# A change to a kernel

A Trainium2 kernel in Tile. Each change is traced through the code before it is run; then its result is given, and at the end why.

## The inputs

From the reference program:

~~~python
D_MODEL = 1024
BATCH = 1
SEQ = 512
DEPTH = 1
CHUNK = 64
Q_BLOCK = 128
EPS = 1e-6
D_MIX = D_MODEL
M_HEADS = 4
M_WIDTH = D_MIX // 2
M_HEAD_DIM = M_WIDTH // M_HEADS
CONV_WIDTH = 4
A_HEADS = 4
A_WIDTH = D_MIX - M_WIDTH
A_HEAD_DIM = A_WIDTH // A_HEADS
A_QK_DIM = A_HEAD_DIM // 2
IN_SIZES = (2 * M_WIDTH, M_WIDTH, M_WIDTH, M_HEADS, M_HEADS, A_WIDTH, A_WIDTH, A_WIDTH)
IN_COLS = sum(IN_SIZES)
IN_SPLITS = tuple(int(s) for s in np.cumsum(IN_SIZES)[:-1])
N_GROUPS = 4
EXPERTS_PER_GROUP = 8
N_EXPERTS = N_GROUPS * EXPERTS_PER_GROUP
TOP_K = 2
D_EXPERT = D_MODEL // 2
MOE_BLOCK = 256
PLE_DIM = 256
MIX_WIDTH = D_MODEL
POOL_WIDTH = MIX_WIDTH // 2
POOL_WINDOWS = (2, 4, 8, 16)
N_POOL_GROUPS = len(POOL_WINDOWS)
POOL_GROUP = POOL_WIDTH // N_POOL_GROUPS
HEAD_DIM = 64
ATTN_WIDTH = MIX_WIDTH - POOL_WIDTH
N_Q_HEADS = ATTN_WIDTH // HEAD_DIM
N_KV_HEADS = 2
GQA_GROUP = N_Q_HEADS // N_KV_HEADS
KV_WIDTH = N_KV_HEADS * HEAD_DIM
WINDOW = 128
BLOCK = 128
def setup_inputs(seed=0):
    out = dict(first_inputs(seed))
    for name, value in second_inputs(seed + 1).items():
        if name != "x":
            out[name + "_2"] = value
    return out
def setup_inputs(seed=0):
    import zlib
    import numpy as np
    out = dict(_drawn_inputs(seed))
    spreads = {}
    factors = {'norm1_w': 2.843,
     'b_igate': 64.0,
     'conv_b': 4.494,
     'm_norm_w': 3.349,
     'q_norm_w': 5.755,
     'k_norm_w': 4.75,
     'lambda_q1': 5.272,
     'a_norm_w': 3.881,
     'norm2_w': 3.847,
     'b_group': 6.177,
     'b_expert': 4.472,
     'attn_sinks_2': 200.0,
     'ln1_b_2': 2.889,
     'ln2_b_2': 3.154,
     'b_ple_gate_2': 8.0}
    for name, (base, spread) in spreads.items():
        noise = np.random.default_rng([zlib.crc32(name.encode()), seed]).standard_normal(out[name].shape)
        drawn = base * np.exp(spread * noise) if base else spread * noise
        out[name] = __import__('jax').numpy.asarray(drawn.astype(out[name].dtype))
    for name, factor in factors.items():
        out[name] = (out[name] * factor).astype(out[name].dtype)
    return out
~~~

## The kernel

This version passes the check below. Parts that the changes do not touch are left out, as marked.

~~~python
# ... lines 1 to 5 stand in the diff
from concourse._compat import with_exitstack
F32 = mybir.dt.float32
F32R = mybir.dt.float32r
BF16 = mybir.dt.bfloat16
I32 = mybir.dt.int32
U32 = mybir.dt.uint32
AF = mybir.ActivationFunctionType
ALU = mybir.AluOpType
AX = mybir.AxisListType
PSUM = bass.MemoryType.PSUM
S, D = 512, 1024
NT = 4
# ... lines 18 to 23 left out
def hybrid_moe_block(ctx: ExitStack, tc: tile.TileContext, A, out):
    nc = tc.nc
    V, P, T, G = nc.vector, nc.scalar, nc.tensor, nc.gpsimd
    def bcast(ap, n, offset=0):
        return bass.AP(tensor=ap.tensor, offset=ap.offset + offset, ap=[[0, 128], [1, n]])
    const = ctx.enter_context(tc.tile_pool(name="const", bufs=1))
    small = ctx.enter_context(tc.tile_pool(name="small", bufs=4))
    big = ctx.enter_context(tc.tile_pool(name="big", bufs=3))
    psp = ctx.enter_context(tc.tile_pool(name="psp", bufs=2, space=PSUM))
    slots = ctx.enter_context(tc.tile_pool(name="slots", bufs=1, side="right"))
    NSLOT = 11
    RO = (10, 0, 1, 13, 14, 11, 12, 2, 4, 3, 5, 6, 7, 8, 9)
    def slot(i, dt=F32):
        if i >= 13:
            return mp.tile([128, 2048], dt, name=f"slot{i}", tag="zz" if i == 13 else "yy", bufs=1)
        if i >= NSLOT:
            return prt.tile([128, 2048], dt, name=f"slot{i}", tag=f"s{i}", bufs=1)
        return slots.tile([128, 2048 if 6 <= i < 10 else WB], dt, name=f"slot{i}", tag=f"s{i}")
    cur = {"raw": (0, 1), "hi": (2, 3), "lo": (4, 5), "n": 0}
    NPS = {"mm": 3, "sc": 2, "pt": 2, "po": 1}
    def bank(tag, shape=(128, 512)):
        return psp.tile(list(shape), F32, name=f"ps_{tag}", tag=tag, bufs=NPS[tag])
    def big_tile(shape, dt, name):
        return big.tile(shape, dt, name=name, tag="b16", bufs=3)
    def wload(parts, nk, n):
# ... lines 49 to 51 left out
        for src, c, *ks in parts:
            if ks:
                nc.sync.dma_start(rv[:, ks[0]:ks[1]], src)
            else:
                nc.sync.dma_start(rv[:, :, o:o + c], src)
                o += c
        return rv
    def wsplit(rv, nk, n, by_head=False, dst=None, eng=None):
# ... lines 60 to 63 left out
        for h in range(2):
# ... lines 65 to 69 left out
            P.activation(h_, r_, AF.Copy)
            (eng or V).tensor_tensor(l_, r_, h_.bitcast(F32), op=ALU.subtract)
        return hv, lv
    def wblock(parts, nk=8, n=256, **kw):
        return wsplit(wload(parts, nk, n), nk, n, **kw)
    def mm3(ps, lh, ll, rh, rl, first=True, last=True):
        seq = list(zip(lh, rh)) + list(zip(lh, rl)) + list(zip(ll, rh))
        for i, (a, b) in enumerate(seq):
            T.matmul(ps, a, b, start=first and i == 0, stop=last and i == len(seq) - 1)
    def rsqrt(dst, xh, n):
        t = small.tile([128, n], I32, name=f"rsi{n}")
        V.tensor_scalar(t, xh.bitcast(I32), 1, None, op0=ALU.logical_shift_right)
# ... lines 82 to 84 left out
        for it in range(3):
# ... lines 86 to 90 left out
            V.scalar_tensor_tensor(dst if it == 2 else y, a, 1.5, y, op0=ALU.subtract, op1=ALU.mult, reverse0=True)
    def run_all(*gens):
        gens = [iter(g) for g in gens]
        while gens:
            gens = [g for g in gens if next(g, StopIteration) is not StopIteration]
    x_in = A["x"].rearrange("o (t p) d -> p (o t) d", p=128)
    w_in = A["w_in"].rearrange("o (k p) n -> p (o k) n", p=128)
    es1 = ExitStack()
    pA = es1.enter_context(tc.tile_pool(name="pA", bufs=1))
    esx = ExitStack()
    px = esx.enter_context(tc.tile_pool(name="px", bufs=2))
    xts = []
    n1 = px.tile([1, D], F32, name="n1", bufs=1)
    nc.scalar.dma_start(n1, A["norm1_w"])
    def wi(c0, n):
        return [(w_in[:, :, c0:c0 + n], n)]
    C_MV, C_MO, C_G, C_AQ, C_AK, C_AV = 1024, 1536, 2048, 2056, 2568, 3080
    for t in range(NT):
        xt = px.tile([128, D], F32, name="xt", bufs=4)
# ... lines 110 to 116 left out
    ones = const.tile([128, 128], F32)
    V.memset(ones, 1.0)
    warm = bank("po")
    for _ in range(N_WARM):
        T.matmul(warm[:, :128], ones, ones, start=True, stop=True)
    n1row = [bank("sc"), bank("sc")]
    for j in range(2):
        T.matmul(n1row[j], ones[0:1], n1[:, 512 * j:512 * j + 512], start=True, stop=True)
    jp = pA.tile([128, 128], I32)
    G.iota(jp, pattern=[[1, 128]], base=0, channel_multiplier=-1)
    ident = const.tile([128, 128], F32)
    V.tensor_scalar(ident, jp, 0.0, None, op0=ALU.is_equal)
# ... lines 129 to 136 left out
    def turn(src, t, dh, dl, nch=8, c0=0):
        for j in range(0, nch, 4):
            pt = bank("pt", (128, 4, 128))
            for c in range(4):
                T.transpose(pt[:, c], src[:, (j + c) * 128:(j + c + 1) * 128], ident)
            ts = slice(t * 128, (t + 1) * 128)
            P.activation(dh[:, c0 + j:c0 + j + 4, ts], pt, AF.Copy)
            V.tensor_tensor(dl[:, c0 + j:c0 + j + 4, ts], pt, dh.bitcast(F32)[:, c0 + j:c0 + j + 4, ts], op=ALU.subtract)
    for t in range(NT):
        xn = px.tile([128, D], F32, name="xn", bufs=4)
        ss = small.tile([128, 1], F32, name="ss")
        P.activation(xn, xts[t], AF.Square, accum_out=ss)
        rs = small.tile([128, 1], F32, name="rs")
        rsqrt(rs, half_ms(ss, D, EPS), 1)
# ... lines 151 to 157 left out
    wk = es1.enter_context(tc.tile_pool(name="wk", bufs=2, reuse_waits="tile"))
    tri_incl = pA.tile([128, 128], F32)
    V.tensor_scalar(tri_incl, jp, 0.0, None, op0=ALU.is_ge)
    tri_strict = const.tile([128, 128], F32)
    V.tensor_scalar(tri_strict, jp, 0.0, None, op0=ALU.is_gt)
# ... lines 163 to 188 left out
    for i, nm in enumerate(("lambda_q1", "lambda_k1", "lambda_q2", "lambda_k2")):
# ... lines 190 to 193 left out
    def tok_proj(w, t, ncol, c0=0):
        hi, lo = w
        ps = bank("mm")
        ts = slice(t * 128, (t + 1) * 128)
        mm3(ps[:, :ncol], [hTh[:, k, ts] for k in range(8)], [hTl[:, k, ts] for k in range(8)],
            [hi[:, k, c0:c0 + ncol] for k in range(8)], [lo[:, k, c0:c0 + ncol] for k in range(8)])
        return ps
    def feat_proj(w, c0):
        hi, lo = w
        ps = bank("mm")
        mm3(ps, [hi[:, k, c0:c0 + 128] for k in range(8)], [lo[:, k, c0:c0 + 128] for k in range(8)],
# ... lines 205 to 222 left out
    def qk_units(c0, b, is_k, blk=None):
        blk = blk or wblock(wi(c0 + 256 * b, 256))
        qn = []
        for t in range(NT):
# ... lines 227 to 230 left out
            P.activation(q, ps[:, :256].rearrange("p (g d) -> p g d", g=4), AF.Copy)
# ... lines 232 to 240 left out
        for h in range(2):
            hd = 2 * b + h
            pt = bank("pt", (128, 4, 128))
# ... lines 244 to 253 left out
    def copy_units(c0, b, dst):
        blk = wblock(wi(c0 + 256 * b, 256), eng=G)
        for t in range(NT):
            ps = tok_proj(blk, t, 256)
            dst(t, b, ps[:, :256])
            yield
    def av_dst(t, b, ps):
        P.activation(av[:, t, 256 * b:256 * b + 256], ps, AF.Copy)
    def mv_dst(t, b, ps):
        P.activation(mv1[:, t, 2 * b:2 * b + 2, :128], ps.rearrange("p (h d) -> p h d", h=2), AF.Copy)
    def mo_units(b):
        n = 256 if b == 0 else 264
        blk = wblock(wi(C_MO + 256 * b, n), n=n)
        for t in range(NT):
            ps = tok_proj(blk, t, n)
            th = wk.tile([128, 256], F32, name="sq")
            P.activation(th, ps[:, :256], AF.Tanh, scale=0.5)
# ... lines 271 to 273 left out
            yield
    def diff_units(h):
        po = bank("po", (128, NT, 128))
        r0s = small.tile([128, NT], F32, name="r0s")
        for t in range(NT):
# ... lines 279 to 283 left out
            scs = [bank("sc"), bank("sc")]
            for c in range(2):
                cs = slice(64 * c, 64 * c + 64)
                T.matmul(scs[c][:, :L], aqT[h][cs, ts], akT[h][cs, :L], start=True, stop=True)
            for c in range(2):
                sc = scs[c]
                V.memset(sc[0:64, L - 64:L], -BIG)
                V.tensor_reduce(nm[:, c:c + 1], sc[:, :L], axis=AX.X, op=ALU.max, negate=True)
                pc = wk.tile([128, S], F32, name=f"p{c}")
                P.activation(pc[:, :L], sc[:, :L], AF.Exp, bias=nm[:, c:c + 1], accum_out=sm[:, c:c + 1])
                p.append(pc)
            yield
# ... lines 296 to 301 left out
            pt = bank("pt", (128, 4, 128))
            for j in range(t + 1):
                T.transpose(pt[:, j], p[0][:, j * 128:(j + 1) * 128], ident)
            aT = wk.tile([128, 4, 128], F32, name="aT")
            P.activation(aT[:, :t + 1], pt[:, :t + 1], AF.Copy)
            for j in range(t + 1):
                T.matmul(po[:, t], aT[:, j], av[:, j, h * 128:(h + 1) * 128], start=j == 0, stop=j == t)
        norm_turn(po, r0s, anc, EPS, 4 + h)
        yield
    def norm_turn(o, f, wcol, eps, chunk):
        ss = small.tile([128, NT], F32, name="qss")
        for t in range(NT):
            sq = wk.tile([128, 128], F32, name="nsq", bufs=1)
            P.activation(sq, o[:, t], AF.Square, scale=f[:, t:t + 1] if f is not None else 1.0, accum_out=ss[:, t:t + 1])
# ... lines 316 to 321 left out
        pt = bank("pt", (128, 4, 128))
        on = wk.tile([128, NT, 128], F32, name="on", bufs=1)
        for t in range(NT):
            P.activation(on[:, t], o[:, t], AF.Copy, scale=rs[:, t:t + 1])
            T.transpose(pt[:, t], on[:, t], ident)
        ptf = pt.rearrange("p a b -> p (a b)")
        hmTh[chunk] = hm_slab(chunk, 0)
        hmTl[chunk] = hm_slab(chunk, 1)
        P.activation(hmTh[chunk], ptf, AF.Copy, scale=wcol)
        V.scalar_tensor_tensor(hmTl[chunk], ptf, wcol, hmTh[chunk].bitcast(F32), op0=ALU.mult, op1=ALU.subtract)
# ... lines 332 to 334 left out
    def gates():
# ... lines 336 to 339 left out
        P.activation(gt[:, 1], gt[:, 0], AF.Exp, scale=-1.0)
        P.activation(gt[:, 2], gt[:, 1], AF.Ln, bias=1.0)
        V.tensor_scalar(gt[:, 3], gf, 0.0, None, op0=ALU.min)
        V.tensor_tensor(gt[:, 3], gt[:, 3], gt[:, 2], op=ALU.subtract)
        pF = bank("sc", (128, NT, 4))
        T.matmul(pF, tri_incl, gt[:, 3], start=True, stop=False, skip_group_check=True)
        for j in range(NT - 1):
            T.matmul(pF[:, j + 1:], ones, gt[:, 3, j:j + 1].to_broadcast([128, NT - 1 - j, 4]),
                     start=False, stop=j == NT - 2, skip_group_check=True)
        V.tensor_tensor(gcol, gi, pF, op=ALU.subtract)
        V.tensor_copy(gt[:, 4], pF)
        pg = bank("sc", (4, 512))
        for t in range(NT):
            T.transpose(pg[:, t * 128:(t + 1) * 128], gcol[:, t], ident)
# ... lines 354 to 356 left out
        V.tensor_tensor_scan(Mrow, grow, grow, 0.0, op0=ALU.max, op1=ALU.max)
# ... lines 358 to 360 left out
        pM = bank("sc", (128, NT, 4))
        for t in range(NT):
            T.transpose(pM[:, t], Mrow[:, t * 128:(t + 1) * 128], ident[:4, :4])
        V.tensor_tensor(gt[:, 5], gt[:, 4], pM, op=ALU.add)
        P.activation(em, gt[:, 5], AF.Exp, scale=-1.0)
    mqk = {}
    def mlstm_proj_units(h):
        blk = wblock([(w_in[:, :, h * 128:(h + 1) * 128], 128), (w_in[:, :, 512 + h * 128:512 + (h + 1) * 128], 128)])
        for i in range(2):
# ... lines 370 to 372 left out
            P.activation(y, ps, AF.Identity, bias=col("conv_b", ch), scale=col("conv_w", 3 * 8 + ch))
# ... lines 374 to 378 left out
            P.activation(th, y, AF.Tanh, scale=0.5)
            V.scalar_tensor_tensor(y, th, 1.0, y, op0=ALU.add, op1=ALU.mult)
            mqk[h, i] = y
            yield
    def mlstm_units(h):
# ... lines 384 to 390 left out
        for j in range(NT):
            n = S - 128 * j
            d = wk.tile([128, n], F32, name=f"D{j}", bufs=1)
# ... lines 394 to 396 left out
            ps = bank("sc")
            T.matmul(ps[:, :n], k[:, 128 * j:128 * (j + 1)], q[:, 128 * j:], start=True, stop=True)
            V.scalar_tensor_tensor(d, ps[:, :n], 0.25 * 128.0 ** -0.5, d, op0=ALU.mult, op1=ALU.mult)
            PT.append(d)
            yield
        o = wk.tile([128, NT, 128], F32, name="oh")
        for t in range(NT):
            pn = bank("pt", (128, 129))
            for j in range(t + 1):
                T.matmul(pn, PT[j][:, (t - j) * 128:(t - j + 1) * 128], mv1[:, j, h], start=j == 0, stop=j == t)
# ... lines 407 to 413 left out
            if t % 2:
                yield
        norm_turn(o, None, col("m_norm_w"), 4 * EPS, h)
        yield
    aq0 = qk_units(C_AQ, 0, False, blk0)
    next(aq0)
    pc0 = bank("pt")
    T.transpose(pc0[:, :r], vrow[:r], ident[:r, :r])
# ... lines 422 to 424 left out
    for _ in range(3):
        next(aq0)
    ak0 = qk_units(C_AK, 0, True, wsplit(raw1, 8, 256, eng=G))
    next(ak0), next(ak0), next(ak0)
    for _ in aq0:
        pass
    next(ak0)
    av0 = copy_units(C_AV, 0, av_dst)
    next(av0), next(av0), next(av0)
# ... lines 434 to 445 left out
    V.scalar_tensor_tensor(neglam, lx[:, 1:2], LAMBDA_INIT, lx[:, 0:1], op0=ALU.subtract, op1=ALU.subtract)
# ... lines 447 to 460 left out
    x1 = big_tile([128, NT, D], F32, "x1")
    def wo_tile(w, ws, ks, t, c0, n):
        ps = bank("mm")
        ts = slice(t * 128, (t + 1) * 128)
        mm3(ps[:, :n], [hmTh[k][:, ts] for k in ks], [hmTl[k][:, ts] for k in ks],
            [w[0][:, i, ws:ws + n] for i in range(len(ks))], [w[1][:, i, ws:ws + n] for i in range(len(ks))])
        xs = x1[:, t, c0:c0 + n]
        V.tensor_tensor(xs, ps[:, :n], xs, op=ALU.add)
    def woA_units():
        for b in range(4):
            w = wblock([(w_out[:, 4:8, 256 * b:256 * b + 256], 256, 0, 4), (w_out[:, 0:2, 256 * b:256 * b + 256], 256, 4, 6)],
                       nk=6, n=256)
            for t in range(NT):
                wo_tile(w, 0, (4, 5, 6, 7, 0, 1), t, 256 * b, 256)
                yield
    run_all(mlstm_units(2), mlstm_proj_units(3))
    G.dma_start(x1, x_in)
    run_all(mlstm_units(3), woA_units())
    woB = wblock([(w_out[:, 2:4], D)], nk=2, n=D)
    es1.close()
    wg_d = A["w_gate"].rearrange("o e (p k) n -> (o e) p k n", p=128)
# ... lines 482 to 488 stand in the diff
    for s in [s for g in GROUPS for s in g]:
        set_start[s] = len(chunk_src)
        for m in range(3):
            for kh in range(2):
# ... lines 493 to 509 stand in the diff
    ring_used = [0]
# ... lines 511 to 524 stand in the diff
    es3 = ExitStack()
    mp = es3.enter_context(tc.tile_pool(name="mp", bufs=2, reuse_waits="tile"))
    h2l = big_tile([128, NT, D], F32R, "h2l")
    h2h = big_tile([128, NT, D], F32R, "h2h")
    def x_tile():
        return mp.tile([128, 2048], F32, name="xT", tag="xT", bufs=1)
    wr = prt.tile([128, 8, 36], F32, name="wr")
    G.dma_start(wr[:, :, 0:4], A["w_group"].rearrange("o (k p) n -> p (o k) n", p=128))
    G.dma_start(wr[:, :, 4:36], A["w_expert"].rearrange("o (k p) n -> p (o k) n", p=128))
    n2p = prt.tile([128, 8], F32, name="n2p")
    G.dma_start(n2p, A["norm2_w"].rearrange("o (p k) -> p (o k)", p=128))
    rb = prt.tile([128, 36], F32, name="rb")
    G.dma_start(rb[:, 0:4], bcast(A["b_group"], 4))
    G.dma_start(rb[:, 4:36], bcast(A["b_expert"], 32))
    pin = prt.tile([128, NT, 256], F32, name="pin")
    G.dma_start(pin, A["p_2"].rearrange("a b (t p) c -> p (a b t) c", p=128))
    praw = prt.tile([128, 2, D], F32, name="praw")
    G.dma_start(praw, A["w_ple_2"].rearrange("o (k p) n -> p (o k) n", p=128))
    for k in range(8):
        V.tensor_scalar(wr[:, k], wr[:, k], col("norm2_w", k), None, op0=ALU.mult)
    xi = x_tile().bitcast(I32)
    ioti = xi[:, :256]
# ... lines 547 to 552 stand in the diff
    G.tensor_copy(iog, iogi)
    lg = prt.tile([128, NT, 40], F32, name="lg")
    G.memset(lg, -3.0e38)
    g8 = prt.tile([128, NT, 8], F32, name="g8")
    e8 = prt.tile([128, NT, 8], F32, name="e8")
    ef = prt.tile([128, NT, 2], F32, name="ef")
    oh = prt.tile([128, NT, 2, 32], F32, name="oh_e")
    tot = prt.tile([128, NT, 32], F32, name="tot")
    rk = prt.tile([128, NT, 2], F32, name="rk")
    slotn = prt.tile([128, NT, 2], F32, name="slotn")
    wt = prt.tile([128, NT, 2], F32, name="wt")
    def one_hot(oh_, sl, t, n):
        o = oh_[:, t, :n]
        V.tensor_scalar(o, io256[:, :n], sl[:, t, 0:1], None, op0=ALU.is_equal)
        V.scalar_tensor_tensor(o, io256[:, :n], sl[:, t, 1:2], o.bitcast(F32), op0=ALU.is_equal, op1=ALU.add)
    def group_hot():
        return prt.tile([128, NT, 256], F32R, name="ohp", bufs=1)
    rss, pls = {}, {}
    def route_a(t):
# ... lines 572 to 576 left out
        for j in range(2):
            pt = bank("pt", (128, 4, 128))
            for c in range(4):
                T.transpose(pt[:, c], xr[:, (4 * j + c) * 128:(4 * j + c + 1) * 128], ident)
            P.activation(hT[:, 4 * j:4 * j + 4], pt, AF.Copy)
# ... lines 582 to 584 left out
        rsqrt(rs, half_ms(ss, D, EPS), 1)
        pl = bank("sc", (128, 36))
        for k in range(8):
            T.matmul(pl, hT[:, k], wr[:, k], start=k == 0, stop=k == 7)
        rss[t], pls[t] = rs, pl
    def route_b(t):
# ... lines 591 to 605 left out
        V.tensor_tensor(oh[:, t], io256[:, None, :32].to_broadcast([128, 2, 32]),
                        ef[:, t, :, None].to_broadcast([128, 2, 32]), op=ALU.is_equal)
        V.tensor_tensor(tot[:, t], oh[:, t, 0], oh[:, t, 1], op=ALU.add)
        pc = bank("sc", (128, 32))
        for j in range(t + 1):
            T.matmul(pc, tri_strict if j == t else ones, tot[:, j], start=j == 0, stop=j == t)
        oj = small.tile([128, 2, 32], F32, name="oj", bufs=1)
        V.tensor_tensor(oj, oh[:, t], pc[:, None, :].to_broadcast([128, 2, 32]), op=ALU.mult)
# ... lines 614 to 618 left out
        V.tensor_tensor(slotn[:, t], near, far, op=ALU.add)
        one_hot(hot0, slotn, t, 256)
    def route_c(t):
        xr, rs = x1[:, t].rearrange("q (p k) -> q k p", k=8), rss[t]
        P.activation(h2h[:, t].rearrange("q (k p) -> q k p", k=8), xr, AF.Copy, scale=rs)
        P.activation(h2.rearrange("q (k p) -> q k p", k=8), xr, AF.Copy, scale=rs)
        G.tensor_tensor(h2l[:, t], h2, h2h.bitcast(F32)[:, t], op=ALU.subtract)
    hot0 = group_hot()
    xb = x_tile()
    hT, h2 = xb[:, :1024].rearrange("p (k s) -> p k s", k=8), xb[:, 1024:]
# ... lines 629 to 635 left out
    def evict_x(xT, j, ps, nb, n):
        if (j // nb) % 2:
            V.tensor_tensor(xT[:, j:j + nb, :n], ps, n2p[:, j:j + nb, None].to_broadcast([128, nb, n]), op=ALU.mult)
        else:
            for c in range(nb):
                P.activation(xT[:, j + c, :n], ps[:, c], AF.Copy, scale=n2p[:, j + c:j + c + 1])
    def dispatch(xt, oh_, n, by_tile=False):
        xT = xt[:, :8 * n].rearrange("p (k n) -> p k n", k=8)
        nb = 512 // n
        def part(ps, j, c, t):
            ds_ = slice((j + c) * 128, (j + c) * 128 + 128)
            for i, hh in enumerate((h2h, h2l)):
                T.matmul(ps[:, c], hh[:, t, ds_], oh_[:, t, :n],
                         start=i == 0 and t == 0 and (c == 0 or not by_tile), stop=i == 1 and t == NT - 1,
                         skip_group_check=by_tile)
        if by_tile:
            pss = [bank(b, (128, nb, n)) for b in ("mm", "mm", "mm", "po")]
            for t in range(NT):
                for j in range(4):
                    for c in range(nb):
                        part(pss[j], nb * j, c, t)
            for j in range(4):
                evict_x(xT, nb * j, pss[j], nb, n)
            return xT
        for j in range(0, 8, nb):
            ps = bank("pt", (128, nb, n))
            for c in range(nb):
                for t in range(NT):
                    part(ps, j, c, t)
            evict_x(xT, j, ps, nb, n)
        return xT
    def turn_hot(oh_, c0, n):
# ... lines 668 to 676 stand in the diff
        lent.extend(free.pop(0) for _ in range(4))
        wv = slot(lent[0], F32R)[:, :4 * S].rearrange("p (i k n) -> p i k n", i=2, k=2)
        pT = slot(lent[1], F32R)[:, :4 * S].rearrange("p (i k s) -> p i k s", i=2, k=2)
        for k in range(2):
            pt = bank("pt", (128, 4, 128))
            for t in range(NT):
                T.transpose(pt[:, t], pin[:, t, k * 128:(k + 1) * 128], ident)
            ptf = pt.rearrange("p a b -> p (a b)")
            P.activation(pT[:, 0, k], ptf, AF.Copy)
            V.tensor_tensor(pT[:, 1, k], ptf, pT.bitcast(F32)[:, 0, k], op=ALU.subtract)
        for h in range(2):
            hs = slice(512 * h, 512 * h + 512)
            P.activation(wv[:, 0], praw[:, :, hs], AF.Copy)
            V.tensor_tensor(wv[:, 1], praw[:, :, hs], wv.bitcast(F32)[:, 0], op=ALU.subtract)
            i = lent[2 + h]
            pres.append((i, slot(i)[:, :4 * S].rearrange("p (t n) -> p t n", t=NT)))
            yield
            for t in range(NT):
                ts = slice(t * 128, (t + 1) * 128)
                ps = bank("mm")
# ... lines 697 to 709 stand in the diff
            ps = bank("mm")
            for kh in range(2):
                for k in range(4):
                    for e in range(ne):
                        T.matmul(ps[w * e:w * e + w], xT[:, 4 * kh + k, c0 + w * e:c0 + w * e + w],
                                 wsrc(m, kh, e, k),
# ... lines 716 to 753 stand in the diff
    gw = prt.tile([128, NT, 8], F32, name="gw")
    for t in range(NT):
        V.tensor_scalar(gw[:, t, 0:1], g8[:, t, 0:1], -1.0, None, op0=ALU.mult)
        P.activation(gw[:, t, 4:8], lg[:, t, 0:4], AF.Exp, bias=gw[:, t, 0:1], accum_out=gw[:, t, 1:2])
    V.tensor_tensor(gw[:, :, 2:3], e8[:, :, 1:2], e8[:, :, 0:1], op=ALU.subtract)
    P.activation(gw[:, :, 2:3], gw[:, :, 2:3], AF.Exp)
    V.scalar_tensor_tensor(gw[:, :, 3:4], gw[:, :, 2:3], 1.0, gw[:, :, 1:2], op0=ALU.add, op1=ALU.mult)
    V.reciprocal(wt[:, :, 0:1], gw[:, :, 3:4])
    V.tensor_tensor(wt[:, :, 1:2], wt[:, :, 0:1], gw[:, :, 2:3], op=ALU.mult)
    cnt, key, pos, capt, of = [zz[:, 1024 + 32 * i:1056 + 32 * i] for i in range(5)]
    oi = zz.bitcast(I32)[0:1, 1184:1216]
    V.tensor_copy(cnt, pcn)
    io32 = io256[:, :32]
    V.scalar_tensor_tensor(key, cnt, 32.0, io32, op0=ALU.mult, op1=ALU.subtract)
    V.tensor_scalar(key[:, :N_FIXED], io256[:, :N_FIXED], -1.0, float(2 ** 20), op0=ALU.mult, op1=ALU.add)
    cmp_ = zz.bitcast(BF16)[:, :1024].rearrange("p (a b) -> p a b", a=32)
    sq32 = [128, 32, 32]
    V.tensor_tensor(cmp_, key[:, None, :].to_broadcast(sq32), key[:, :, None].to_broadcast(sq32), op=ALU.is_gt)
    V.tensor_reduce(pos, cmp_, axis=AX.X, op=ALU.add)
    c1 = cmp_[0:1]
    V.tensor_tensor(c1, pos[0:1, None, :].to_broadcast([1, 32, 32]), io32[0:1, :, None].to_broadcast([1, 32, 32]),
                    op=ALU.is_equal)
# ... lines 776 to 778 left out
    order.append(oi)
    V.tensor_scalar(capt, pos, 2.0 * N_PAIR, 32.0, op0=ALU.is_lt, op1=ALU.mult)
    V.tensor_scalar(capt, capt, 32.0, None, op0=ALU.add)
    ohp = zz[:, 768:1024].rearrange("p (t c e) -> p t c e", t=NT, c=2)
    ptk, near2, far2 = [zz[:, 1216 + 8 * i:1224 + 8 * i].rearrange("p (t c) -> p t c", t=NT) for i in range(3)]
    V.tensor_tensor(ohp, oh, pos[:, None, None, :].to_broadcast([128, NT, 2, 32]), op=ALU.mult)
    V.tensor_reduce(ptk, ohp, axis=AX.X, op=ALU.add)
    V.tensor_tensor(ohp, io32[:, None, None, :].to_broadcast([128, NT, 2, 32]),
                    ptk[:, :, :, None].to_broadcast([128, NT, 2, 32]), op=ALU.is_equal)
    V.tensor_scalar(near2, ptk, 32.0, 32.0 * 2 * N_PAIR, op0=ALU.mult, op1=ALU.add)
    V.scalar_tensor_tensor(near2, ptk, 64.0, near2, op0=ALU.mult, op1=ALU.min)
    V.tensor_tensor(near2, near2, rk, op=ALU.add)
    V.tensor_scalar(far2, ptk, 2.0 * N_PAIR, 32.0, op0=ALU.is_lt, op1=ALU.mult)
# ... lines 792 to 797 stand in the diff
    wds = prt.tile([128, NT, 32, 2], F32R, name="wds")
    V.tensor_copy(wds[:, :, :, 0], wd[:, :, 0])
    V.tensor_tensor(wds[:, :, :, 1], wd[:, :, 0], wds.bitcast(F32)[:, :, :, 0], op=ALU.subtract)
    def slot_weights(oh_, c0, ps):
        ne, w = len(ps), 128 // len(ps)
        pw = bank("po", (128, 2 * ne))
# ... lines 804 to 810 stand in the diff
    def overflow():
        NB = 24
        novi = prt.tile([128, 32], I32, name="novi")
        nov = prt.tile([128, 32], F32, name="nov")
        V.tensor_tensor(nov, cnt, capt, op=ALU.subtract)
        V.tensor_scalar(novi, nov, 0.0, 63.0, op0=ALU.max, op1=ALU.add)
        V.tensor_scalar(novi, novi, 6, None, op0=ALU.logical_shift_right)
        V.tensor_copy(nov, novi)
        oincl = prt.tile([128, 32], F32, name="oincl")
        V.tensor_tensor_scan(oincl, nov, nov, 0.0, op0=ALU.add, op1=ALU.bypass)
        obase = prt.tile([128, 32], F32, name="obase")
        V.tensor_tensor(obase, oincl, nov, op=ALU.subtract)
        novt = prt.tile([1, 1], I32, name="novt")
        V.tensor_copy(novt, oincl[0:1, 31:32])
        n_over = nc.values_load(novt[0:1, 0:1], min_val=0, max_val=NB - 1)
        with tc.If(n_over > 0):
            osl = prt.tile([128, NT, 2], F32, name="osl")
            V.tensor_scalar(obase, obase, 64.0, None, op0=ALU.mult)
            V.tensor_tensor(obase, obase, capt, op=ALU.subtract)
            for t in range(NT):
# ... lines 831 to 837 left out
                V.tensor_tensor(osl[:, t], b0, q0, op=ALU.subtract)
            ce = zz[0:1, :NB * 32].rearrange("p (b e) -> p b e", b=NB)
            V.tensor_tensor(ce, io256[0:1, :NB, None].to_broadcast([1, NB, 32]),
                            oincl[0:1, None, :].to_broadcast([1, NB, 32]), op=ALU.is_ge)
            oe = prt.tile([1, NB], F32, name="oe")
            V.tensor_reduce(oe, ce, axis=AX.X, op=ALU.add)
            oei = prt.tile([1, NB], I32, name="oei")
# ... lines 845 to 847 left out
                nc.sync.dma_start(oetab.rearrange("b o -> o b"), oei)
            with tc.For_i(0, n_over, 1) as i:
                ei = prt.tile([1, 1], I32, name="lei")
                nc.sync.dma_start(ei, oetab[bass.ds(i, 1)])
                ev = nc.sync.value_load(ei[0:1, 0:1], min_val=0, max_val=31)
                oh_ = group_hot()
                pw = bank("po", (128, 2))
                for t in range(NT):
                    one_hot(oh_, osl, t, 64)
                    for c in range(2):
                        o = small.tile([128, 64], F32, name="o1", tag="oj", bufs=1)
# ... lines 859 to 904 stand in the diff
    FR = [i for i in free + held if i < NSLOT] + lent
    cur.update(raw=(FR[0], FR[1]), hi=(FR[2], FR[3]), lo=(FR[4], FR[5]), n=0)
    w_in2 = A["w_in_2"].rearrange("o (k p) n -> p (o k) n", p=128)
    def wi2(*spans):
        return wblock([(w_in2[:, :, a:b], b - a) for a, b in spans])
    kv = wi2((1024, 1280))
    h_h = big_tile([128, 8, S], F32R, "h_h")
    h_l = big_tile([128, 8, S], F32R, "h_l")
    def tok3(w, t, ncol, c0=0):
        hi, lo = w
        ps = bank("mm")
        ts = slice(t * 128, (t + 1) * 128)
        mm3(ps[:, :ncol], [h_h[:, k, ts] for k in range(8)], [h_l[:, k, ts] for k in range(8)],
            [hi[:, k, c0:c0 + ncol] for k in range(8)], [lo[:, k, c0:c0 + ncol] for k in range(8)])
        return ps
    def feat3(w, c0, ps=None, a=0, b=S):
        hi, lo = w
        ps = ps or bank("mm")
        mm3(ps[:, a:b], [hi[:, k, c0:c0 + 128] for k in range(8)], [lo[:, k, c0:c0 + 128] for k in range(8)],
# ... lines 924 to 929 left out
    es6 = ExitStack()
    pa = es6.enter_context(tc.tile_pool(name="pa", bufs=2, reuse_waits="tile"))
# ... lines 932 to 935 left out
    for i in range(3):
        G.memset(pads[i][:, :16], 0.0)
    G.memset(kT[0][64:], 0.0)
    G.memset(kT[1][:64], 0.0)
    def swa_units(c, qT):
        sc = pa.tile([128, NT, 2, 256], F32, name="sc")
        mx = small.tile([128, NT, 2], F32, name="wmx")
        for n in range(NT):
            j0 = 0 if n else 128
            ps = bank("sc", (128, 2, 256))
            for g in range(2):
                T.matmul(ps[:, g, j0:], qT[:, n * 128:(n + 1) * 128], kT[g][:, (n - 1) * 128 + j0:(n + 1) * 128],
                         start=True, stop=True)
            V.scalar_tensor_tensor(sc[:, n, :, j0:], ps[:, :, j0:], 0.125, bias[:, c, :, j0:],
                                   op0=ALU.mult, op1=ALU.add)
            V.tensor_reduce(mx[:, n], sc[:, n, :, j0:], axis=AX.X, op=ALU.max)
            yield
        sk = sink[:, None, :, c].to_broadcast([128, NT, 2])
        V.tensor_tensor(mx, mx, sk, op=ALU.max)
# ... lines 955 to 957 left out
        V.tensor_tensor(es_, nm, sk, op=ALU.add)
# ... lines 959 to 962 left out
        def soft(n):
            j0 = 0 if n else 128
            for g in range(2):
                P.activation(sc[:, n, g, j0:], sc[:, n, g, j0:], AF.Exp, bias=nm[:, n, g:g + 1],
# ... lines 967 to 969 left out
            scn = sc[:, n, :, j0:]
            G.tensor_tensor(scn, scn, rr[:, n, :, None].to_broadcast([128, 2, 256 - j0]), op=ALU.mult)
        def mix(n):
            nj = 2 if n else 1
            pt = bank("pt", (128, 2, 2, 128))
            eT = pa.tile([128, 2, 2, 128], F32, name="eT")
            for g in range(2):
                for j in range(2 - nj, 2):
                    T.transpose(pt[:, g, j], sc[:, n, g, j * 128:(j + 1) * 128], ident)
            if n % 2:
                V.tensor_copy(eT[:, :, 2 - nj:], pt[:, :, 2 - nj:])
            else:
                P.activation(eT[:, :, 2 - nj:], pt[:, :, 2 - nj:], AF.Copy)
            for j in range(2 - nj, 2):
                for g in range(2):
                    gs = slice(64 * g, 64 * g + 64)
                    T.matmul(po[gs, n], vv[:, n - 1 + j, gs], eT[:, g, j], start=j == 2 - nj, stop=j == 1,
                             skip_group_check=True)
        soft(0)
        yield
        for n in range(NT):
# ... lines 991 to 993 left out
            yield
        pof = po.rearrange("p a b -> p (a b)")
        P.activation(yTh[1][:, c], pof, AF.Copy)
        V.tensor_tensor(yTl[1][:, c], pof, yTh[1].bitcast(F32)[:, c], op=ALU.subtract)
        yield
    def pool_group(g, ps):
        w = 2 ** (g + 1)
        P.activation(pads[0][:, 16:], ps, AF.Copy)
        src, dst = 0, 1
        for st in range(g + 1):
            d = 2 ** st
            V.tensor_tensor(pads[dst][:, 16:], pads[src][:, 16:], pads[src][:, 16 - d:16 + S - d], op=ALU.add)
            src, dst = dst, (2 if dst == 1 else 1)
        sT = pads[src][:, 16:]
        V.tensor_tensor(sT[:, :16], sT[:, :16], cfix[:, g], op=ALU.mult)
        dT = pa.tile([128, S], F32, name="dT", bufs=1)
        V.scalar_tensor_tensor(dT, sT, 1.0 / w, pads[0][:, 16:], op0=ALU.mult, op1=ALU.subtract)
        yield
        po = bank("mm")
        T.matmul(po, wp[:, g], dT, start=True, stop=True)
        P.activation(yTh[0][:, g], po, AF.Copy, scale=col("pool_scale_2", g))
        V.scalar_tensor_tensor(yTl[0][:, g], po, col("pool_scale_2", g), yTh[0].bitcast(F32)[:, g],
                               op0=ALU.mult, op1=ALU.subtract)
    qTs = {}
    def q_units(b):
        q0 = 512 + 128 * b
        w = wsplit(wload([(w_in2[:, :, q0 + 256 * g:q0 + 256 * g + 128], 128) for g in range(2)], 8, 256), 8, 256, True)
        for c in range(2):
            ps = feat3(w, 128 * c)
            qT = pa.tile([128, S], F32, name="qT")
            P.activation(qT, ps, AF.Copy)
            qTs[2 * b + c] = qT
            yield
    def u_units(b):
        w = wi2((256 * b, 256 * b + 256))
        for c in range(2):
            ps = feat3(w, 128 * c)
            yield from pool_group(2 * b + c, ps)
            yield
    for t in range(NT + 1):
        if t < NT:
            turn(x1[:, t], t, h_h, h_l)
        if t:
            ps = tok3(kv, t - 1, 256)
            V.tensor_copy(vv[:, t - 1], ps[:, 128:256])
            P.activation(kk[:, t - 1], ps[:, :128], AF.Copy)
    pt = bank("pt", (128, 4, 128))
    for t in range(NT):
        T.transpose(pt[:, t], kk[:, t], ident)
    ptf = pt.rearrange("p a b -> p (a b)")
    P.activation(kT[0][:64], ptf[:64], AF.Copy)
    P.activation(kT[1][64:], ptf[64:], AF.Copy)
    for _ in fill[0]:
        pass
    for h, (i, v) in enumerate(pres):
        nc.scalar.dma_start(ple[h].rearrange("(t p) n -> p t n", p=128), v)
    scr = pa.tile([128, NT, 2, 256], F32, name="sc")
    ndi = scr.bitcast(I32)[:, 0, 0]
    G.iota(ndi, pattern=[[1, 256]], base=-128, channel_multiplier=-1)
# ... lines 1053 to 1056 left out
    V.tensor_tensor(ob, ob, ob2, op=ALU.add)
# ... lines 1058 to 1066 left out
    G.iota(cnt, pattern=[[1, 16]], base=1, channel_multiplier=0)
# ... lines 1068 to 1075 left out
    def wo2_block(r0, nh):
        return wblock([(w_out2[:, r0:r0 + 4, 512 * nh:512 * nh + 512], 512)], nk=4, n=512)
    def wo2_tile(w, ks, t, nh):
        ps = bank("mm")
# ... lines 1080 to 1082 left out
        xs = x1[:, t, 512 * nh:512 * nh + 512]
        if ks[0] == 0:
            V.scalar_tensor_tensor(xs, xs, ALPHA, ps, op0=ALU.mult, op1=ALU.add)
        else:
            V.scalar_tensor_tensor(xs, ps, 1.0, xs, op0=ALU.mult, op1=ALU.add, accum_out=acc[:, t, nh:nh + 1])
    def wo2A_units():
        for nh in range(2):
            w = wo2_block(0, nh)
            for t in range(NT):
                wo2_tile(w, (0, 1, 2, 3), t, nh)
                yield
# ... lines 1094 to 1098 left out
    es7 = ExitStack()
    pv = es7.enter_context(tc.tile_pool(name="pv", bufs=2, reuse_waits="tile"))
    def row(nm):
        t = pv.tile([128, D], F32, name="row")
        nc.scalar.dma_start(t, bcast(A[nm], D))
        return t
    acc = const.tile([128, NT, 4], F32, name="acc")
    def layer_norm(t, gr, br, n):
        aj = small.tile([128, 4], F32, name="aj")
        nmu = small.tile([128, 1], F32, name="nmu")
        V.tensor_scalar(aj[:, :n], acc[:, t, :n], -1.0 / D, 0.0, op0=ALU.mult, op1=ALU.add, accum_out=nmu)
        ss = small.tile([128, 1], F32, name="ss")
        sq = pv.tile([128, D], F32, name="lnsq", bufs=1)
# ... lines 1112 to 1114 left out
        rsqrt(rs, half_ms(ss, D, 1e-5), 1)
# ... lines 1116 to 1119 left out
    for nh in range(2):
        raw = slot(cur["raw"][cur["n"] % 2])[:, :2048].rearrange("p (k n) -> p k n", k=4)
        for g in range(2):
            nc.sync.dma_start(raw[64 * g:64 * g + 64], w_out2h[2 + g, :, :, 512 * nh:512 * nh + 512])
        wB.append(wsplit(raw, 4, 512))
    for t in range(NT):
        for nh in range(2):
            wo2_tile(wB[nh], (4, 5, 6, 7), t, nh)
# ... lines 1128 to 1138 left out
    for hf in range(2):
# ... lines 1140 to 1148 left out
        for b in range(8):
            c0 = 2048 * hf + 256 * b
# ... lines 1151 to 1166 left out
        for nb in range(4):
            cs = slice(256 * nb, 256 * nb + 256)
            last = hf == 1 and nb == 3
            pss = [bank("mm"), bank("mm"), bank("sc"), bank("sc")]
            ws = {}
# ... lines 1172 to 1208 left out
    order = [(0, 0), (0, 1), (0, 2), (1, 0), (0, 3), (1, 1), (1, 2), (1, 3)]
# ... lines 1210 to 1216 left out
        ps = tok3(wg[b], t, 256)
        z = pv.tile([128, 256], F32, name="z", bufs=4)
        V.tensor_tensor(z, ps[:, :256], bg[:, cs], op=ALU.add)
        P.activation(z, z, AF.Tanh, scale=0.5)
# ... lines 1221 to 1244 left out
~~~

## The check

Each version is built for the chip and then run in the instruction-level simulator with its race detector on. The run must end, and the outputs must be finite and agree with the reference within bounds. A version can fail by a data race, a semaphore race, a deadlock, NaN or inf, wrong values, a read of memory that it has not written, or a refusal by the build. The simulator fills memory that was never written with NaN and refuses most reads of bytes that still belong to an earlier tile. Tile gives a tile its slot at its first write; tiles of one tag take their slots in the order in which the code first writes them, while other ready work may be reordered; a deadlock over slots is found when the kernel is built.

## Change 1, to the kernel above

~~~diff
--- before.py
+++ after.py
@@ -1,5 +1,5 @@
 import math
-from contextlib import ExitStack
+from contextlib import ExitStack, nullcontext
 import concourse.bass as bass
 import concourse.tile as tile
 from concourse import mybir
@@ -482,7 +482,7 @@
     wu_d = A["w_up"].rearrange("o e (p k) n -> (o e) p k n", p=128)
     wd_d = A["w_down"].rearrange("o e (p k) n -> (o e) p k n", p=128)
     N_FIXED, N_PAIR = 4, 8
-    GROUPS = ((0, 1), (8, 9), (2, 3), (4, 5), (6, 7), (10, 11))
+    GROUPS = ((0, 1), (8, 9), (2, 3), (4, 5), (10, 11), (6, 7))
     def positions(s):
         return range(2 * s, 2 * s + 2) if s < N_PAIR else range(4 * s - 16, 4 * s - 12)
     chunk_src, set_start = [], {}
@@ -493,17 +493,19 @@
                 for p in positions(s):
                     chunk_src.append((m, kh, p))
     chunks = []
-    S_PLE = GROUPS[-1][0]
-    cap = [set_start[S_PLE] + len(RO) - 2 - 4]
+    S_PLE = GROUPS[4][0]
+    cap = [set_start[S_PLE] + NSLOT - 4]
     order = []
     expert_of = {}
+    last_load = []
     def chunk_ap(m, kh, p):
         ks = slice(4 * kh, 4 * kh + 4) if m < 2 else slice(2 * kh, 2 * kh + 2)
         src = (wg_d, wu_d, wd_d)[m]
         if p < N_FIXED:
             return src[p, :, ks, :]
         if p not in expert_of:
-            expert_of[p] = nc.sync.value_load(order[0][0:1, p:p + 1], min_val=0, max_val=31)
+            with tc.issue_after(last_load[0]) if last_load else nullcontext():
+                expert_of[p] = nc.sync.value_load(order[0][0:1, p:p + 1], min_val=0, max_val=31)
         return src[bass.ds(expert_of[p], 1)].rearrange("e p k n -> p (e k) n")[:, ks, :]
     free = list(RO)
     held = []
@@ -511,14 +513,15 @@
     def load_chunks(at):
         while ring_used[0] < at:
             i = held.pop(0)
-            if i < 13:
+            if i < NSLOT:
                 free.append(i)
             ring_used[0] += 1
         while free and len(chunks) < min(cap[0], len(chunk_src)):
             held.append(free.pop(0))
             m, kh, p = chunk_src[len(chunks)]
             c = slot(held[-1])[:, :2048].rearrange("p (k n) -> p k n", k=2 if m == 2 else 4)
-            nc.sync.dma_start(c, chunk_ap(m, kh, p))
+            src = chunk_ap(m, kh, p)
+            last_load[:] = [nc.sync.dma_start(c, src).ins]
             chunks.append(c)
     es_rt = ExitStack()
     prt = es_rt.enter_context(tc.tile_pool(name="prt", bufs=1, reuse_waits="tile"))
@@ -547,6 +550,10 @@
     G.iota(ioti, pattern=[[1, 256]], base=0, channel_multiplier=0)
     io256 = prt.tile([128, 256], F32, name="io256")
     G.tensor_copy(io256, ioti)
+    psi = xi[:, 288:300]
+    G.iota(psi, pattern=[[128, 12]], base=-768, channel_multiplier=1)
+    pslot = prt.tile([128, 12], F32, name="pslot")
+    G.tensor_copy(pslot, psi)
     iogi = xi[:, 256:288]
     G.iota(iogi.rearrange("p (a b) -> p a b", a=4), pattern=[[1, 4], [0, 8]], base=0, channel_multiplier=0)
     iog = prt.tile([128, 32], F32, name="iog")
@@ -668,9 +675,7 @@
         pt = bank("pt", (128, NT, 128))
         for t in range(NT):
             T.transpose(pt[:n, t], oh_.bitcast(F32)[:, t, c0:c0 + n], ident)
-        oT = yy[:, 3].rearrange("p (t n) -> p t n", t=NT)
-        P.activation(oT[:n], pt[:n], AF.Copy)
-        return oT
+        P.activation(oTs[0][:n].rearrange("p (t n) -> p t n", t=NT), pt[:n], AF.Copy)
     pres, lent = [], []
     def ple_units():
         cap[0] = len(chunk_src)
@@ -697,13 +702,16 @@
                 mm3(ps, [pT[:, 0, k, ts] for k in range(2)], [pT[:, 1, k, ts] for k in range(2)],
                     [wv[:, 0, k] for k in range(2)], [wv[:, 1, k] for k in range(2)])
                 P.activation(pres[h][1][:, t], ps, AF.Copy, scale=0.5)
-                yield
+                if t % 2:
+                    yield
+        free.extend(lent[:2])
+        del lent[:2]
     fill = [iter(()), 0]
     def fill_in():
         if fill[1]:
             fill[1] -= 1
-            next(fill[0])
-    def expert_rows(xT, c0, n, hot, wsrc, w=64):
+            next(fill[0], None)
+    def expert_rows(xT, c0, n, w, weight, y, wsrc, between=lambda: None):
         ne = n // w
         gu = []
         for m in range(2):
@@ -716,38 +724,50 @@
                                  start=kh == 0 and k == 0, stop=kh == 1 and k == 3, skip_group_check=True)
             gu.append(ps)
             fill_in()
-        oT, ws = hot()
         sl = zz[:, :512]
         P.activation(sl[:n], gu[0][:n], AF.Silu)
         V.tensor_tensor(sl[:n], sl[:n], gu[1][:n], op=ALU.mult)
+        between()
         pt = bank("pt", (128, 4, 128))
         for c in range(4):
             T.transpose(pt[:, c, :n], sl[:n].rearrange("s (p c) -> s c p", c=4)[:, c], ident[:n, :n])
         hT = zz[:, 512:1024].rearrange("p (c n) -> p c n", c=4)
         P.activation(hT[:, :, :n], pt[:, :, :n], AF.Copy)
+        ws = weight()
+        pss = [bank("mm"), bank("mm")]
+        for kh in range(2):
+            for nh in range(2):
+                for k in (2 * kh, 2 * kh + 1):
+                    for e in range(ne):
+                        T.matmul(pss[nh][w * e:w * e + w], hT[:, k, w * e:w * e + w], wsrc(2, nh, e, k),
+                                 start=k == 0, stop=k == 3, skip_group_check=True)
         for nh in range(2):
-            ps = bank("mm")
-            for k in range(4):
-                for e in range(ne):
-                    T.matmul(ps[w * e:w * e + w], hT[:, k, w * e:w * e + w], wsrc(2, nh, e, k),
-                             start=k == 0, stop=k == 3, skip_group_check=True)
-            yh, yl = yy[:, alt("y")], yy[:, 2]
-            P.activation(yh[:n], ps[:n], AF.Copy, scale=ws[:n])
-            V.scalar_tensor_tensor(yl[:n], ps[:n], ws[:n], yh.bitcast(F32)[:n], op0=ALU.mult, op1=ALU.subtract)
+            ps = pss[nh]
+            yh, yl = [y[:n, i, 512 * nh:512 * nh + 512] for i in range(2)]
+            P.activation(yh, ps[:n], AF.Copy, scale=ws[:n])
+            V.scalar_tensor_tensor(yl, ps[:n], ws[:n], yh.bitcast(F32), op0=ALU.mult, op1=ALU.subtract)
+            fill_in()
+    def combine(parts, n=128):
+        for nh in range(2):
             for t in range(NT):
                 pc = bank("sc")
-                T.matmul(pc, oT[:n, t], yh[:n], start=True, stop=False)
-                T.matmul(pc, oT[:n, t], yl[:n], start=False, stop=True)
+                for i, (oT, y) in enumerate(parts):
+                    for l in range(2):
+                        T.matmul(pc, oT[:n, 128 * t:128 * t + 128], y[:n, l, 512 * nh:512 * nh + 512],
+                                 start=i == 0 and l == 0, stop=i == len(parts) - 1 and l == 1)
                 xs = x1[:, t, 512 * nh:512 * nh + 512]
                 V.tensor_tensor(xs, pc, xs, op=ALU.add)
-            fill_in()
     xT = dispatch(x_tile(), hot0, 256, by_tile=True)
     pcn = bank("po", (128, 32))
     for t in range(NT):
         T.matmul(pcn, ones, tot[:, t], start=t == 0, stop=t == NT - 1)
     zz = mp.tile([128, 2048], F32, name="zz", tag="zz", bufs=1)
-    yy = mp.tile([128, 4, 512], F32R, name="yy", tag="yy", bufs=1)
-    turns = {"y": 0, "lw": 0}
+    ys = [mp.tile([128, 2, D], F32R, name="ya", tag="yy", bufs=1), prt.tile([128, 2, D], F32R, name="yb", tag="s11", bufs=1)]
+    so = prt.tile([128, 4, 512], F32R, name="so", tag="s12", bufs=1)
+    SMID = 768.0
+    srow = [so[:, c] for c in range(2)]
+    oTs = [so[:, 2 + i] for i in range(2)]
+    turns = {"lw": 0}
     def alt(nm):
         turns[nm] ^= 1
         return turns[nm]
@@ -792,6 +812,17 @@
     V.tensor_tensor(far2, rk, far2, op=ALU.subtract)
     V.tensor_scalar(far2, far2, 32.0, -65536.0, op0=ALU.is_ge, op1=ALU.mult)
     V.tensor_tensor(slotn, near2, far2, op=ALU.add)
+    def slot_rows():
+        for c in range(2):
+            ps = bank("sc")
+            for t in range(NT):
+                dg = zz[:, 1280 + 128 * t:1408 + 128 * t]
+                V.tensor_scalar(dg, ident, slotn[:, t, c:c + 1], None, op0=ALU.mult)
+                T.matmul(ps[:, 128 * t:128 * t + 128], ones, dg, start=True, stop=True, skip_group_check=True)
+            V.tensor_scalar(srow[c], ps, -SMID, None, op0=ALU.add)
+    def hot_rows(st, oT):
+        V.tensor_scalar(oT, srow[0].bitcast(F32), pslot[:, st:st + 1], None, op0=ALU.is_equal)
+        V.scalar_tensor_tensor(oT, srow[1].bitcast(F32), pslot[:, st:st + 1], oT.bitcast(F32), op0=ALU.is_equal, op1=ALU.add)
     wd = zz[:, 512:768].rearrange("p (t c e) -> p t c e", t=NT, c=2)
     V.tensor_tensor(wd, ohp, wt[:, :, :, None].to_broadcast([128, NT, 2, 32]), op=ALU.mult)
     V.tensor_tensor(wd[:, :, 0], wd[:, :, 0], wd[:, :, 1], op=ALU.add)
@@ -804,7 +835,7 @@
         for t in range(NT):
             T.matmul(pw, oh_[:, t, c0:c0 + 128], wds[:, t, ps[0]:ps[0] + ne].rearrange("p e i -> p (e i)"),
                      start=t == 0, stop=t == NT - 1)
-        ws = mp.tile([128, 1], F32, name="ws", bufs=3)
+        ws = mp.tile([128, 1], F32, name="ws", bufs=5)
         for e in range(ne):
             V.tensor_reduce(ws[w * e:w * e + w], pw[w * e:w * e + w, 2 * e:2 * e + 2], axis=AX.X, op=ALU.add)
         return ws
@@ -859,46 +890,71 @@
                         V.tensor_scalar(o, io256[:, :64], osl[:, t, c:c + 1], None, op0=ALU.is_equal)
                         T.matmul(pw[:64, 0:1], o, wt[:, t, c:c + 1], start=t == 0 and c == 0,
                                  stop=t == NT - 1 and c == 1)
-                ws = mp.tile([128, 1], F32, name="ws", bufs=3)
+                ws = mp.tile([128, 1], F32, name="ws", bufs=5)
                 V.tensor_copy(ws[:64], pw[:64, 0:1])
                 xb = x_tile()
                 xT = dispatch(xb, oh_, 64)
-                oT = turn_hot(oh_, 0, 64)
+                turn_hot(oh_, 0, 64)
                 def wsrc(m, half, e, k):
                     i = alt("lw")
                     w = xb[:, 512 + 512 * i:1024 + 512 * i]
                     src = (wg_d, wu_d, wd_d)[m][bass.ds(ev, 1)].rearrange("e p k n -> p (e k) n")
                     nc.sync.dma_start(w, src[:, 4 * half + k] if m < 2 else src[:, k, 512 * half:512 * half + 512])
                     return w
-                expert_rows(xT, 0, 64, lambda: (oT, ws), wsrc)
+                expert_rows(xT, 0, 64, 64, lambda: ws, ys[0], wsrc)
+                combine([(oTs[0], ys[0])], 64)
                 V.tensor_scalar(osl, osl, -64.0, None, op0=ALU.add)
+    def hots(g):
+        oh_ = group_hot()
+        sl = small.tile([128, NT, 2], F32, name="slp")
+        V.tensor_scalar(sl, slotn, -128.0 * GROUPS[g][0], None, op0=ALU.add)
+        for t in range(NT):
+            one_hot(oh_, sl, t, 256)
+        return oh_
+    def weigh(g, oh_):
+        return [slot_weights(oh_, 128 * i, positions(st)) for i, st in enumerate(GROUPS[g])]
+    def prepare(g):
+        oh_ = hots(g)
+        ready[:] = [dispatch(x_tile(), oh_, 256), weigh(g, oh_)]
+    ready = [xT, None]
+    pending = []
+    def flush():
+        if pending:
+            combine(pending)
+            pending.clear()
     for g, sets in enumerate(GROUPS):
-        if g:
-            oh_ = group_hot()
-            sl = small.tile([128, NT, 2], F32, name="slp")
-            V.tensor_scalar(sl, slotn, -128.0 * sets[0], None, op0=ALU.add)
-            for t in range(NT):
-                one_hot(oh_, sl, t, 256)
-            xT = dispatch(x_tile(), oh_, 256)
-        else:
-            oh_ = hot0
+        xT, wss = ready
         for i, st in enumerate(sets):
             ps = positions(st)
             if st == S_PLE:
                 load_chunks(set_start[st])
-                fill[:] = [ple_units(), 6]
+                fill[:] = [ple_units(), 8]
                 fill_in()
             def wsrc(m, half, e, k):
                 c = set_start[st] + len(ps) * (2 * m + (half if m < 2 else k // 2))
-                if e == 0 and k == 0 and (m < 2 or half == 0):
+                if e == 0 and (k == 0 if m < 2 else half == 0 and k % 2 == 0):
                     load_chunks(c)
                 return chunks[c + e][:, k] if m < 2 else chunks[c + e][:, k % 2, 512 * half:512 * half + 512]
-            def hot():
-                return turn_hot(oh_, 128 * i, 128), slot_weights(oh_, 128 * i, ps)
-            expert_rows(xT, 128 * i, 128, hot, wsrc, 128 // len(ps))
+            def between():
+                if i == 0:
+                    flush()
+                    if g == 0:
+                        slot_rows()
+                        wss.extend(weigh(0, hot0))
+                elif g != 1 and g + 1 < len(GROUPS):
+                    prepare(g + 1)
+            if g == 0 and i == 0:
+                wss = []
+            expert_rows(xT, 128 * i, 128, 128 // len(ps), lambda i=i: wss[i], ys[i], wsrc, between)
+            hot_rows(st, oTs[i])
+        pending[:] = [(oTs[i], ys[i]) for i in range(2)]
         if g == 1:
+            flush()
             load_chunks(set_start[GROUPS[2][0]])
             overflow()
+            last_load.clear()
+            prepare(g + 1)
+    flush()
     es3.close()
     es_rt.close()
     ple = tc.dram_tile([2, S, 512], F32, name="ple")
~~~

### Trace

1. Hunks in order.
- Import: adds `nullcontext`.
- `GROUPS`: swaps (10, 11) with (6, 7).
- `S_PLE`, `cap`: still set 10; the cap becomes `set_start + NSLOT - 4`. `last_load` and `issue_after` touch the SP `value_load`s.
- `load_chunks`: slots 11 and 12 now also leave the ring.
- `pslot`: one int iota in `xi[:, 288:300]`, copied to [128, 12] fp32.
- `turn_hot`: writes `oTs[0]`.
- `ple_units`: fewer yields, and it returns two lent slots. `fill` becomes 8.
- `expert_rows`: `between`, a late `weight()`, two `mm` banks at once, output into `y`.
- `combine`: up to four matmuls per `sc` bank.
- Tiles: `ya` (tag yy), `yb` (tag s11), `so` (tag s12).
- `slot_rows`, `hot_rows`; `ws` gets bufs=5.
- Overflow and main loop: `prepare`, `pending`, `flush`.

2. Ring start. `RO` gives chunk 0→slot 10, 1→0, 2→1, 3→13, 4→14, 5→11, 6→12, 7→2. Fifteen chunks load first, positions 0 to 3 only, so no `order` is needed. Popping chunks 3 to 6 drops four slots, leaving 11. At c=8, chunks 8 to 18 are in the ring. A four-position set needs c..c+3, which is present.

3. Do the new tiles write over live weights? `zz` (slot 13) is written in program order before chunk 3 is read. Its first write waits for the set-0 gate matmuls, which need only `xT`; `xT` does not need `zz`, so there is no cycle. `so` (slot 12, chunk 6) is first written in `slot_rows`, inside `between()`, after the m=1 matmuls that read chunk 6. `ya` (chunk 4) and `yb` (chunk 5) come later still. Sizes: 2·1024·4 = 8192 B and 4·512·4 = 8192 B, equal to the 2048-column fp32 slots sharing those tags.

4. PLE point. Chunks before set 10: 24+48+24+24 = 120. The cap is 127. At `load_chunks(120)` seven slots are held (120..126) and four are free, exactly what `lent.extend(free.pop(0) for _ in range(4))` takes. Set 10 then runs with seven slots: at c, chunks c..c+6 are held and c..c+3 needed. Enough.

5. Does the generator reach its end, and when? Each h yields at `pres.append` and at t=1, 3, so six yields, and the seventh `next` runs `free.extend(lent[:2])`. `fill_in` runs once at the start, four times in set 10, then after m=0 and m=1 in set 11: that is the seventh. The eighth meets `next(fill[0], None)`. The returned slots hold `wv` and `pT`, whose last matmuls are already traced. `lent` keeps the two `pres` slots. `FR` has nine plus two entries, with `pres` at 9 and 10 as before; later uses of `FR` in left-out lines are unseen.

6. `mm` banks, three. With `gu[0]` live, `fill_in` takes two banks in turn and `gu[1]` follows. Could this lock? The PLE evictions are ScalarE copies placed before the Silu, so each PLE bank is freed without needing `gu`. Slots come from a free pool, so `gu[1]` takes the one released. After m=1 two are live and the PLE tiles share the third. With `pss`, both are evicted without needing another `mm` bank. No cycle results.

7. Down-projection order: kh, nh, k in (2kh, 2kh+1), e. For a pair set, kh=0 uses c=base+8,9 and kh=1 uses base+10,11. `load_chunks(c)` fires at half 0 and even k. At kh=1 it frees the kh=0 chunks after both nh halves have been traced. `start=k == 0` and `stop=k == 3` fall once per bank and per e; the e rows are 32 or 64 wide, whole quadrants, so one e's start does not clear another's bits, as the Trainium skill's PSUM page gives the zero region.

8. `slot_rows`. `dg` occupies zz columns 1280 to 1791; `near2`, `far2` end at 1240 and `oi` is 1184..1215, so the routing data survive. The product with `ones` puts `slotn` of token 128t+j in column 128t+j of every partition, with a single nonzero term. Each t has its own columns and start+stop; a later start clears only bits and nothing accumulates afterwards. VectorE reads the bank and writes SBUF, legal.

9. Do the F32R values compare exactly? Slots run 0..1535: position 16 starts at 1024, position 31 ends at 1535. Minus 768 this is -768..767, small integers. `pslot[p, st]` = 128·st + p - 768, also integer. Over-capacity tokens sit near -66000 and match nothing, rounded or not. `psi` columns 288..299 do not meet 0..287. `pslot` is written before its first use in `hot_rows`.

10. `combine` uses `oT` [slot, token] as stationary and `y` [slot, column] as moving, both F32R. The result is [token, 512], one bank. High and low parts of both sets add in one group, with start only on the first. This equals the two former additions.

11. Reuse across groups. Group 0, i=0: `flush` is empty, `slot_rows`, then `wss.extend(weigh(0, hot0))`; `weight()` reads `wss[0]` afterwards. i=1: `prepare(1)` writes a new x tile after set 1's gate and up matmuls have been traced, and rewrites `ohp` after its readers. Group 1, i=0: `flush()` reads `ys` and `oTs` before `ys[0]` and `oTs[0]` are rewritten. Middle, g=3: i=1 prepares (10, 11) from base 10. Last, g=5: no prepare, then the final `flush()` before `es3.close()`. Live `ws`: one or two of the current group plus two new ones, within five.

12. Overflow. Group 1 is flushed first, so `ys[0]` and `oTs[0]` are free. `turn_hot` touches only `so[:, 2]`, not `srow`. `wsrc(2, nh, e, k)` loads column half nh of row block k, matching the new nesting. `combine(..., 64)` reads rows :64, all written. `prepare(2)` follows, after x and `ohp` were reused.

13. SP order. `issue_after` places `value_load` behind the previous chunk load, an instruction earlier in program order. `value_load` waits for `oi`, hence `zz`, hence chunk 3's matmuls, whose load is earlier too. The edge creates no loop. `last_load.clear()` after the If drops references across the block. Position 16 first appears at chunk 24, after `order.append(oi)`.

14. Space: `pslot` and two more `ws` are a few dozen bytes each; the total cannot be formed from the printed lines.

15. Weighing: slot release, ring counts, slot numbering and deferred reads agree. The riskiest new access is the deferred read of `ys` and `oTs`, closed by `flush()` in `between` at i == 0 and after g == 1. What remains is builder behaviour around `issue_after` and the unseen `FR` uses. The forecast is a pass.

Verdict before the run: it passes the check (chance of passing: 83 in 100).

### Result

The version passed the check. It also gave the right result on a Trainium2 chip.

## Why change 1 passed

A near version deadlocked:

~~~text
DeadlockException: Deadlock detected!
Tile xT_5201 (needed by I-5099, BassTileConditionalBlock from kernel.py::856) is waiting for a slot of tag 'xT' (without tag= or offset=, a tile's tag is its name) of pool 'mp' (bufs=1); all of that tag's slots are held by xT_4846.
If the tiles on a line above must be live at the same time, raise bufs= for their tag or give some of them another tag.
  line 1293, in kernel: with tile.TileContext(nc) as tc:
~~~

From that version to this one (the hunks that bear on the fault; 3 others are left out):

~~~diff
--- before.py
+++ after.py
@@ -913,4 +914,7 @@
     def weigh(g, oh_):
         return [slot_weights(oh_, 128 * i, positions(st)) for i, st in enumerate(GROUPS[g])]
+    def prepare(g):
+        oh_ = hots(g)
+        ready[:] = [dispatch(x_tile(), oh_, 256), weigh(g, oh_)]
     ready = [xT, None]
     pending = []
@@ -938,7 +942,6 @@
                         slot_rows()
                         wss.extend(weigh(0, hot0))
-                elif g + 1 < len(GROUPS):
-                    oh_ = hots(g + 1)
-                    ready[:] = [dispatch(x_tile(), oh_, 256), weigh(g + 1, oh_)]
+                elif g != 1 and g + 1 < len(GROUPS):
+                    prepare(g + 1)
             if g == 0 and i == 0:
                 wss = []
@@ -951,4 +954,5 @@
             overflow()
             last_load.clear()
+            prepare(g + 1)
     flush()
     es3.close()
~~~

The easiest place to break is the single `xT` slot of pool `mp`: `x_tile()` asks for `bufs=1`. `overflow()` takes that tile inside its `tc.If`, with `xb = x_tile()`, and the Tile notes say such a block is scheduled as one unit.

In the near version, `between()` ran `dispatch(x_tile(), oh_, 256)` for group 2 during set 9, because its guard was only `elif g + 1 < len(GROUPS)`. The readers of that tile are the gate and up matmuls of group 2, traced after `overflow()`. The block needed the slot before it could run, while the holder could release it only through work behind the block. The message names both sides: the `BassTileConditionalBlock` needs `xT_5201`, and `xT_4846` holds the slot. That `xT_4846` is group 2's tile is likely; the message does not say so.

Here `elif g != 1 and g + 1 < len(GROUPS)` skips the early dispatch, and `prepare(g + 1)` stands after `overflow()`. When the block is reached, the last `xT` is group 1's, whose readers are all traced earlier. The deciding rule, from the message and the code, is that a `bufs=1` tile may not stay live across a block that needs another tile of its tag. At the other group boundaries no such block stands between `prepare` and its readers.

The trace in hindsight. The forecast was right. Step 12 came nearest: "`prepare(2)` follows, after x and `ohp` were reused" states the order that matters. It never said that an earlier `prepare(2)` would hold the only `xT` slot across the `tc.If`, and step 11 did not mention the `g != 1` guard. Step 15 ranked `ys` and `oTs` as riskiest instead.



Step 5 left the later use of `FR` to unseen lines, and step 15 kept doubt about `issue_after`; the pass settles both for the build and the simulator, and the correct chip run supports them. Step 14 formed no total; the build accepted the space.

To carry over. When work for the next group is hoisted ahead to overlap, check every tile it leaves live against each conditional block before its readers: if the block takes another tile of the same `bufs=1` tag and the live tile can be released only through work behind the block, the build deadlocks.
